# A change to a kernel

A Trainium2 kernel in raw Bass. Each change is traced through the code before it is run; then its result is given, and at the end why.

## The inputs

From the reference program:

~~~python
D_MODEL = 1024
BATCH = 1
SEQ = 512
DEPTH = 1
DEC_BATCH = 8
DEC_SEQ = 4
PAST_LEN = 4096
PAGE_SIZE = 128
HEAD_DIM = 64
MIX_WIDTH = D_MODEL
ML_WIDTH = D_MODEL // 4
ML_HEADS = ML_WIDTH // HEAD_DIM
ML_CHUNK = 64
LRU_WIDTH = D_MODEL // 4
LRU_BLOCKS = LRU_WIDTH // HEAD_DIM
LRU_C = 8.0
CONV_W = 4
NSA_WIDTH = MIX_WIDTH - ML_WIDTH - LRU_WIDTH
NSA_HEADS = NSA_WIDTH // HEAD_DIM
NSA_KV_HEADS = 2
NSA_REP = NSA_HEADS // NSA_KV_HEADS
NSA_KV_WIDTH = NSA_KV_HEADS * HEAD_DIM
CMP_BLK = 32
CMP_HID = 2 * HEAD_DIM
SLC_BLK = 64
N_SEL = 16
WINDOW = 512
WIN_QBLK = 128
SEL_QBLK = 128
FORCE_BONUS = 100.0
XA_HEADS = 4
XA_HEAD_DIM = 128
XA_INNER = XA_HEADS * XA_HEAD_DIM
N_MEM = 256
N_GROUPS = 4
EXP_PER_GROUP = 4
N_EXPERTS = N_GROUPS * EXP_PER_GROUP
EXP_FF = 256
TOP_FINE = 2
EPS = 1e-6
NEG = -1e30
IN_NAMES = ('ml_q', 'ml_k', 'ml_v', 'ml_o', 'ml_i', 'ml_f', 'lru_x', 'lru_g', 'nsa_q', 'k_cmp', 'v_cmp', 'k_slc', 'v_slc', 'k_win', 'v_win', 'nsa_gate')
~~~

The reference program's inputs, by name, type and shape:

~~~text
x_prompt: float32 [1, 512, 1024]
x_sample: float32 [8, 4, 1024]
cache_nsa_kv: float32 [1, 320, 128, 4, 2, 64]
state_nsa_win: float32 [1, 8, 512, 2, 2, 64]
state_mlstm_C: float32 [1, 8, 4, 64, 64]
state_mlstm_n: float32 [1, 8, 4, 64]
state_mlstm_m: float32 [1, 8, 4]
state_rglru_h: float32 [1, 8, 256]
state_rglru_conv: float32 [1, 8, 3, 256]
cache_mem_kv: float32 [1, 8, 256, 2, 4, 128]
page_table: int32 [8, 32]
mem_prompt: float32 [1, 256, 1024]
norm_mix: float32 [1, 1024]
w_in: float32 [1, 1024, 2848]
ml_i_bias: float32 [1, 4]
ml_f_bias: float32 [1, 4]
conv_w: float32 [1, 4, 256]
conv_b: float32 [1, 256]
lru_wa: float32 [1, 4, 64, 64]
lru_ba: float32 [1, 256]
lru_wx: float32 [1, 4, 64, 64]
lru_bx: float32 [1, 256]
lru_lambda: float32 [1, 256]
phi_w1: float32 [1, 2, 2048, 128]
phi_b1: float32 [1, 2, 128]
phi_w2: float32 [1, 2, 128, 64]
cmp_pos: float32 [1, 2, 32, 64]
mix_norm: float32 [1, 1024]
w_out: float32 [1, 1024, 1024]
norm_xa: float32 [1, 1024]
norm_mem: float32 [1, 1024]
xa_wq: float32 [1, 1024, 512]
xa_wkv: float32 [1, 1024, 1024]
xa_wo: float32 [1, 512, 1024]
norm_ffn: float32 [1, 1024]
router_gw: float32 [1, 1024, 4]
router_gb: float32 [1, 4]
router_ew: float32 [1, 1024, 16]
router_eb: float32 [1, 16]
exp_w_gate: float32 [1, 16, 1024, 256]
exp_w_up: float32 [1, 16, 1024, 256]
exp_w_down: float32 [1, 16, 256, 1024]
final_norm: float32 [1024]
~~~

## The kernel

This version passes the check below. Parts that the changes do not touch are left out, as marked.

~~~python
from contextlib import ExitStack
import numpy as np
import concourse.bass as bass
from concourse import mybir
F32 = mybir.dt.float32
I32 = mybir.dt.int32
F32R = mybir.dt.float32r
ALU = mybir.AluOpType
ACT = mybir.ActivationFunctionType
AX = mybir.AxisListType.X
P = 128
D = 1024
KT = D // P
TP = 512
NB, ST = 8, 4
TS = NB * ST
NT = TP + TS
QT = TP // P
HD = 64
MLH = 4
G, REP = 2, 4
PAGE, PAST = 128, 4096
NPB = PAST // PAGE
CT = PAST // 256
NCB = PAST // 32
PCB = TP // 32
WIN = 512
XH, XD, NM = 4, 128, 256
NE, FF = 16, 256
NOV = (2 * NT) // (P + 1)
NSL = NE + NOV
HALF = NT // 2
EPS = 1e-6
NEG = -1e30
RING = 4
# ... lines 36 to 41 left out
CONST = {}
_at = 0
for _name, _n in (("ident", P), ("ones", P), ("headones", P), ("causal", P), ("blocked", P), ("eps", 1),
# ... lines 45 to 48 left out
    if _name == "before":
        NCST = _at
    CONST[_name] = (_at, _n)
# ... lines 52 to 85 left out
    new = np.empty((32, NB, TS))
# ... lines 87 to 106 left out
    past = (slope[:, None] * (np.arange(PAST)[None, :] - qpos[:, None])).astype(np.float32)
# ... lines 108 to 112 left out
class Chain:
    def __init__(self, eng, sem, base=0):
        self.eng, self.sem, self.base, self.n = eng, sem, base, 0
    def step(self, ins):
        self.n += 1
        ins.then_inc(self.sem, 1)
        self.eng.wait_ge(self.sem, self.base + self.n)
class Semaphores:
    def __init__(self, nc):
        self.nc, self.part = nc, []
    def __call__(self, name):
        self.part.append(self.nc.alloc_semaphore(name=name))
        return self.part[-1]
    def keep(self):
        self.part = []
    def end_part(self):
        self.nc.clear_and_free_semaphores(self.part)
        self.part = []
        self.nc.all_engine_barrier()
def build(nc, I, O, K):
    with ExitStack() as ctx:
        sem = Semaphores(nc)
        def sb(name, shape, dt=F32):
            return ctx.enter_context(nc.sbuf_tensor(name, shape, dt))
        bank = [ctx.enter_context(nc.psum_tensor(f"bank{n}", [P, 512], F32)) for n in range(8)]
        gemm_big, gemm_small = bank[0:2], bank[2:4]
        work = bank[4:8]
        cst = sb("cst", [P, NCST])
# ... lines 141 to 143 left out
        yT = sb("yT", [P, KT, NT])
        memtok = sb("memtok", [P, 2, 2 * XH * XD])
        def const(name, rows=P):
            o, n = CONST[name]
            return cst[0:rows, o:o + n]
        ident = const("ident")
# ... lines 150 to 153 left out
        stage, first, dmas = {}, RING, 0
# ... lines 155 to 211 left out
        def act_copy(act, dst, par, n=NT):
# ... lines 213 to 215 left out
        def dve_copy(dve, dst, par, n=NT):
# ... lines 217 to 227 left out
        stdt = sb("stdt", [P, NT])
# ... lines 229 to 287 left out
        def store(eng, dst, src, scattered=False):
            stores[0] += 16
            return eng.dma_start(dst, src, allow_slow_non_contiguous=scattered).then_inc(out_dma, 16)
        QB = sb("QB", [P, NB, 32])
        ksn, kwn = sb("ksn", [P, TS]), sb("kwn", [P, TS])
        vnew = sb("vnew", [TS, 2, P])
        gq = sb("gq", [32, NB, 3])
# ... lines 295 to 313 left out
            turned, turned_out = sem("turned"), sem("turned_out")
# ... lines 315 to 668 left out
                        def step(x, t):
                            return x[:, k, TP:NT].rearrange("p (b t) -> p b t", t=ST)[:, :, t]
# ... lines 671 to 820 left out
                    def scores(n):
                        h, kt = steps[n]
                        k, o = h // 2, HD * (h % 2)
                        if kt == 0:
                            if h:
                                pe.wait_ge(e_ready, QT * h)
                            pe.matmul(work[0][:, 0:TP], const(f"head{h}", MLH), mx[:, 0:TP],
                                      start=True, stop=True).then_inc(mb_ready, 1)
                        if n == 0:
                            pe.wait_ge(samp_w, 1)
                        if n >= 2:
                            pe.wait_ge(w_ready, n - 1)
                        pe.matmul(work[1 + n % 2][:, 0:TP - P * kt], pT[o:o + HD, T_K + k, P * kt:P * kt + P],
                                  pT[o:o + HD, T_Q + k, P * kt:TP], start=True, stop=True).then_inc(s_ready, 1)
# ... lines 835 to 1077 left out
        with ExitStack() as c5:
# ... lines 1079 to 1091 left out
            with nc.Block() as block:
# ... lines 1093 to 1134 left out
                def _(dve):
# ... lines 1136 to 1151 left out
                    for g in range(G):
                        rows = slice(HD * g, HD * g + HD)
                        for r in range(REP):
                            at = 16 * g + ST * r
# ... lines 1156 to 1176 left out
        with ExitStack() as c6:
# ... lines 1178 to 1187 left out
            cs_mm, nchain, c_exp, pc_mm, pc_out = (
                sem(f"nsa_{n}") for n in ("cs_mm", "chain", "c_exp", "pc_mm", "pc_out"))
            s_mm, s_max, p_exp, d_ready, pt_mm, pt_out, pv_mm, y_out, pc_ready = (
# ... lines 1191 to 1193 left out
            with nc.Block() as block:
# ... lines 1195 to 1199 left out
                def _(pe):
                    pe.wait_ge(qz_zero, 1)
                    pe.wait_ge(qz_ready, 1)
                    for qt in range(QT):
                        for r in range(REP):
                            for g in range(G):
                                at = PCB * (REP * qt + r)
# ... lines 1207 to 1216 left out
                    def scores(n):
                        r, br, qt, g = steps6[n]
                        if n >= 4:
                            pe.wait_ge(s_max, n - 3)
                        pe.matmul(work[n % 4][:, 0:P * qt + P], qz[:, g, r, P * qt:P * qt + P],
                                  pT[:, (T_KS, T_KW)[br], 0:P * qt + P],
                                  start=True, stop=True).then_inc(s_mm, 1)
                    def values(n):
                        r, br, qt, g = steps6[n]
# ... lines 1226 to 1241 left out
                    for n, (r, br, qt, g) in enumerate(steps6):
# ... lines 1243 to 1246 left out
                        if n >= 2:
                            pe.wait_ge(pt_out, n - 1)
# ... lines 1249 to 1251 left out
                        mm.then_inc(pt_mm, 1)
# ... lines 1253 to 1256 left out
                def _(act):
# ... lines 1258 to 1265 left out
                    for n, (r, br, qt, g) in enumerate(steps6):
# ... lines 1267 to 1269 left out
                        act.wait_ge(pt_mm, n + 1)
                        if n >= 2:
                            act.wait_ge(pv_mm, n - 1)
                        act.activation(PT[:, n % 2, 0:L], gemm_small[n % 2][:, 0:L], ACT.Copy).then_inc(pt_out, 1)
# ... lines 1274 to 1278 left out
                    act.activation(yT[:, 7, 0:TP], gemm_big[1][:, :], ACT.Copy).then_inc(y_out, 1)
                @block.vector
                def _(dve):
# ... lines 1282 to 1286 left out
                    dve.wait_ge(cs_mm, 2)
# ... lines 1288 to 1293 left out
                    flat = sc[:, :, :, :, :].rearrange("p q g r n -> p (q g r) n")
# ... lines 1295 to 1313 left out
                    def top(n):
                        r, br, qt, g = steps6[n]
                        L = P * qt + P
                        dve.wait_ge(s_mm, n + 1)
                        if n >= 4:
                            dve.wait_ge(pt_mm, n - 3)
# ... lines 1320 to 1335 left out
        with ExitStack() as c7:
            def t7(name, shape, dt=F32):
                return c7.enter_context(nc.sbuf_tensor(name, shape, dt))
            R = 32
            w1 = [t7(f"w1s{kv}", [P, 16, P]) for kv in range(2)]
            w2 = t7("w2s", [P, 3, P])
            both = t7("both", [2 * R, PAST])
            ss, past = both[0:R, :], both[R:2 * R, :]
            sw = t7("sw", [R, WIN])
            sn = t7("sn", [R, 2, TS])
            rawc = t7("rawc", [P, CT // 2, 2, 2, P])
            kv = t7("kv", [P, CT, 2, 2, P])
            rw = t7("rw", [P, 4, 2, P])
            ZT = t7("ZTs", [P, 2, 16, G, NCB])
# ... lines 1350 to 1362 stand in the diff
            c7_const, s_w2z, s_w2 = sem("past_here"), sem("w2s_zero"), sem("phis_here")
            rawc_here = [sem(f"rawc_here{j}") for j in range(CT)]
            raw0_here = [sem(f"raw0_here{j}") for j in range(CT // 2)]
            kv_here = [sem(f"kv_here{j}") for j in range(CT // 2)]
# ... lines 1367 to 1385 stand in the diff
            def page_numbers(eng_type, b, j):
                _, page = nc.values_load_multi_w_load_instructions(
                    pages[0:1, bass.ds(b * NPB + 2 * j, 16)], engines=[eng_type],
                    min_val=0,
                    max_val=I["cache_nsa_kv"].shape[1] - 1)
                return page
            def page_half(eng, dst, page, half, kinds):
                return eng.dma_start(dst[64 * half:64 * half + 64, :, :, :].rearrange("p a c n -> p a (c n)"),
                                    cache[bass.ds(page, 1), :, :, kinds, :].rearrange(
# ... lines 1395 to 1397 left out
            def load_raw(eng, kind, here, b, tiles, turned):
                for j in tiles:
                    if j % 8 == 0:
                        page = page_numbers(kind, b, j)
                    if turned is not None:
                        eng.wait_ge(z_mm, turned + (j + 1))
                        eng.wait_ge(pg_here, 16)
                    for half in range(2):
# ... lines 1406 to 1412 stand in the diff
            def copy_z(copy, eng, b, tiles, who):
                for j in tiles:
                    if COPIER[j] != who:
                        continue
                    eng.wait_ge(z_mm, b * CT + (j + 1))
                    for g in range(G):
                        for a in range(2):
                            ins = copy(ZT[HD * a:HD * a + HD, :, :, g, 8 * j:8 * j + 8],
                                       work[j % 2][HD * g:HD * g + HD, 256 * a:256 * a + 256].rearrange(
                                           "p (v n c) -> p v c n", v=2, c=16))
                    ins.then_inc(z_out[who], 1)
            with nc.Block() as block:
                @block.sync
                def _(sp):
                    sp.dma_start(past[:, :], K["past"]).then_inc(c7_const, 16)
                    sp.wait_ge(s_w2z, 1)
                    load_phi(sp, w1, w2, s_w2)
                    sp.wait_ge(pg_here, 16)
                    def load_kv(b):
                        sp.wait_ge(o_mm, b * NPT_ + 2)
                        sp.dma_start(rw[:, :, :, :], I["state_nsa_win"][0, bass.ds(b, 1)].rearrange(
                            "b (c p) v g d -> p (b c) v (g d)", p=P)).then_inc(rw_here, 16)
# ... lines 1435 to 1441 stand in the diff
                    with sp.Fori(0, NB) as b:
                        load_kv(b)
                @block.gpsimd
                def _(pool):
                    pool.memset(w2[:, :, :], 0.0).then_inc(s_w2z, 1)
                    pool.wait_ge(pg_here, 16)
                    load_raw(pool, POOL, lambda j: rawc_here[j], 0, early, None)
                    load_raw(pool, POOL, lambda j: rawc_here[j], 1, early, 0)
                    with pool.Fori(0, NB - 2) as b:
                        load_raw(pool, POOL, lambda j: rawc_here[j], b + 1, late, b * CT)
                        load_raw(pool, POOL, lambda j: rawc_here[j], b + 2, early, b * CT + CT)
                    load_raw(pool, POOL, lambda j: rawc_here[j], NB - 1, late, (NB - 2) * CT)
# ... lines 1454 to 1464 stand in the diff
                            if j >= 2:
                                copied(pe, b, j - 2)
# ... lines 1467 to 1569 stand in the diff
                                                 work[2][:, 256 * kv_:256 * kv_ + 256], ACT.Gelu_apprx_tanh,
# ... lines 1571 to 1599 stand in the diff
                        act.wait_ge(m_ready, b * 2 + 2)
                        act.activation(sn[:, 0, :], sn[:, 0, :], ACT.Exp, bias=st[:, 4:5], accum_out=st[:, 6:7])\
                            .then_inc(e_ready, 1)
# ... lines 1603 to 1673 stand in the diff
                        dve.tensor_scalar(st[:, 7:8], st[:, 12:13], -1.0, None, ALU.mult).then_inc(m_ready, 1)
                        masked(1)
# ... lines 1676 to 1719 stand in the diff
        NR, NQ = 4 + NE, QT + 1
        rb = ctx.enter_context(nc.sbuf_tensor("rb", [P, NR], F32))
        with ExitStack() as c8:
            nparts = [c8.enter_context(nc.sbuf_tensor(n, [P, KT, NT], F32R)) for n in ("n_high", "n_low")]
# ... lines 1724 to 1737 left out
            with nc.Block() as block:
# ... lines 1739 to 1779 left out
                def _(act):
                    for k in range(KT):
                        act.activation(nT[:, k, :], yT[:, k, :], ACT.Square).then_inc(hsq, 1)
# ... lines 1783 to 1792 left out
                def _(dve):
# ... lines 1794 to 1797 left out
                    dve.reciprocal(hstd[:, :], hstd[:, :]).then_inc(hinv, 1)
                    before = x_cuts[0]
                    for k in range(KT + 2):
                        if k < KT:
                            dve.wait_ge(hspread, k + 1)
                            for i in range(2):
                                half = slice(HALF * i, HALF * i + HALF)
# ... lines 1805 to 1830 left out
            with ExitStack() as c9:
# ... lines 1832 to 1856 left out
                with nc.Block() as block:
# ... lines 1858 to 1869 left out
                    def _(pe):
# ... lines 1871 to 1877 left out
                        def scores(n):
                            h, qt = steps9[n]
                            if n >= 4:
                                pe.wait_ge(xp_exp, n - 3)
                            pe.matmul(work[n % 4][:, 0:NM], qx[:, h, P * qt:P * qt + P], KTx[:, h, :],
                                      start=True, stop=True).then_inc(xs_mm, 1)
                        def values(n):
                            h, qt = steps9[n]
                            if qt == 0 and h >= 2:
                                pe.wait_ge(xo_out, h - 1)
                            pe.wait_ge(xt_out, n + 1)
                            for c in range(2):
                                mm = pe.matmul(gemm_big[h % 2][:, P * qt:P * qt + P],
                                               memtok[:, c, 512 + P * h:512 + P * h + P],
                                               PTx[:, n % 2, P * c:P * c + P], start=(c == 0), stop=(c == 1))
                            mm.then_inc(xv_mm, 1)
# ... lines 1894 to 1912 left out
                        def turn(b):
                            pe.wait_ge(kx_here[b % 2], 16 * (b // 2 + 1))
                            if b:
                                pe.wait_ge(sk_out, 2 * b)
                            for i in range(2):
                                for h in (2 * i, 2 * i + 1):
                                    for c in range(2):
                                        at = NM * (h % 2) + P * c
                                        mm = pe.transpose(work[i][:, at:at + P], kx[:, b % 2, c, P * h:P * h + P], ident)
                                mm.then_inc(sk_mm, 1)
# ... lines 1923 to 2297 left out
                    def turned(n):
                        act.wait_ge(xt_mm, n + 1)
                        act.activation(XT[:, n % 2, 0:4, :], work[0][:, :].rearrange("p (k t) -> p k t", k=4), ACT.Copy)\
                            .then_inc(xt_act, 1)
# ... lines 2302 to 2427 left out
                    def turned(n):
                        dve.wait_ge(xt_mm, n + 1)
                        dve.tensor_copy(XT[:, n % 2, 4:8, :], work[1][:, :].rearrange("p (k t) -> p k t", k=4))\
                            .then_inc(xt_dve, 1)
# ... lines 2432 to 2491 left out
    arrays, ins = {}, {}
# ... lines 2493 to 2495 left out
        ins[name] = nc.dram_tensor(f"in_{name}", a.shape, mybir.dt.from_np(a.dtype), kind="ExternalInput").ap()
# ... lines 2497 to 2502 left out
    for name, shape in _OUTS:
# ... lines 2504 to 2507 left out
~~~

## The check

Each version is built for the chip and then run in the instruction-level simulator with its race detector on. The run must end, and the outputs must be finite and agree with the reference within bounds. A version can fail by a data race, a semaphore race, a deadlock, NaN or inf, wrong values, a read of memory that it has not written, or a refusal by the build. The simulator fills memory that was never written with NaN and refuses most reads of bytes that still belong to an earlier tile.

## Change 1, to the kernel above

~~~diff
--- before.py
+++ after.py
@@ -1350,13 +1350,12 @@
             hid = t7("hids", [P, 2, G, NCB])
             kc = t7("kcs", [P, NCB])
             vc = t7("vcs", [NCB, P])
-            Qb = t7("Qb", [P, R])
             KTb = t7("KTb", [P, 2, 512])
-            PTs = t7("PTs", [P, 2, 512])
+            PTs, PT0 = t7("PTs", [P, 2, 8 * R]), t7("PT0", [P, 3 * R])
             pn = t7("pn", [R, NCB])
             sel = t7("sel", [R, 4, 65])
             top8 = t7("top8", [R, 2, 8])
-            bnb = stdt[0:R, NB * NPB:NB * NPB + TS + 1]
+            bnb = stdt[0:R, NB * NPB:NB * NPB + 1]
             st = t7("st", [R, 18])
             Os = t7("Os", [R, P])
             rawc2 = ring[:, :, :, :].rearrange("p u k n -> p (u k n)").rearrange("p (j a c n) -> p j a c n", a=2, c=2, n=P)
@@ -1367,19 +1366,18 @@
             rw_here = sem("rw_here")
             z_mm, h_mm, h_ready, kc_mm, kc_out = (sem(f"s_{n}") for n in ("z_mm", "h_mm", "h", "kc_mm", "kc_out"))
             z_out = [sem(f"s_z_out{n}") for n in ("a", "v")]
-            qb_ready, cs_mm, pn_exp, pn_sub, pn_ready, imp_mm = (
-                sem(f"s_{n}") for n in ("qb", "cs_mm", "pn_exp", "pn_sub", "pn", "imp_mm"))
+            cs_mm, pn_exp, pn_sub, pn_ready, imp_mm, imp_out = (
+                sem(f"s_{n}") for n in ("cs_mm", "pn_exp", "pn_sub", "pn", "imp_mm", "imp_out"))
             kt_mm, kt_out, sl_mm, sl_out = (
                 sem(f"s_{n}") for n in ("kt_mm", "kt_out", "sl_mm", "sl_out"))
             m_ready, e_ready, pt_mm, pt_out, o_mm, o_ready, ot_mm, chain7 = (
                 sem(f"s_{n}") for n in ("m", "e", "pt_mm", "pt_out", "o_mm", "o", "ot_mm", "chain"))
             NKT = CT // 2 + 1
-            NPT_ = 10
-            CH = 33
+            NPT_ = 6
             def settled(dve):
-                dve.memset(bnb[:, TS:TS + 1], 0.0)
-            def settled_pe(pe, n=0, sem_=None):
-                ins = pe.transpose(work[3][:, 384:512], ident, ident)
+                dve.memset(bnb[:, 0:1], 0.0)
+            def settled_pe(pe, n=0, sem_=None, bank_=gemm_small[1]):
+                ins = pe.transpose(bank_[:, 0:P], ident, ident)
                 if n:
                     ins.then_inc(sem_, n)
             cache = I["cache_nsa_kv"][0].rearrange("n (p a) c g d -> n p a c (g d)", a=2)
@@ -1406,7 +1404,17 @@
                         page_half(eng, raw_slot(j), page[2 * (j % 8) + half], half, slice(0, 2)).then_inc(here(j), 16)
             early, late = range(CT // 2), range(CT // 2, CT)
             SP, POOL = mybir.EngineType.SP, mybir.EngineType.Pool
-            COPIER = [0] * 13 + [1] * 3
+            COPIER = [0, 1, 0, 0, 1, 0, 0, 1, 0, 1, 0, 0, 1, 0, 1, 0]
+            def probs(n):
+                if n == 0:
+                    return [(pn[:, :], vc[:, :], 0, P), (sn[:, 1, :], vnew[:, 1, :], 2, TS), (sn[:, 0, :], vnew[:, 0, :], 1, TS)]
+                if n == 1:
+                    return [(sw[:, P * i:P * i + P], rw[:, i, 1, :], 2, P) for i in range(4)]
+                return [(ss[:, 256 * j + a:256 * j + 256:2], kv[:, j, a, 1, :], 1, P)
+                        for j in range(4 * n - 8, 4 * n - 4) for a in range(2)]
+            def o_at(br):
+                at = P * (0, 2, 1)[br]
+                return work[3][0:R, at:at + P]
             def copied(eng, b, j):
                 who = COPIER[j]
                 eng.wait_ge(z_out[who], b * COPIER.count(who) + (COPIER[:j].count(who) + 1))
@@ -1435,7 +1443,7 @@
                         for j in range(CT):
                             if j % 8 == 0:
                                 page = page_numbers(SP, b, j)
-                            sp.wait_ge(o_mm, b * NPT_ + (3 + j // 2))
+                            sp.wait_ge(o_mm, b * NPT_ + (3 + j // 4))
                             for half in range(2):
                                 page_half(sp, kv[:, j, :, :, :], page[2 * (j % 8) + half], half, slice(2, 4)).then_inc(kv_here[j // 2], 16)
                     load_raw(sp, SP, lambda j: raw0_here[j - CT // 2], 0, late, None)
@@ -1454,11 +1462,11 @@
                 @block.tensor
                 def _(pe):
                     pe.wait_ge(s_w2, 80)
-                    def turn_raw(b, tiles, first=False):
+                    def turn_raw(b, tiles):
                         for j in tiles:
                             if j in early:
                                 pe.wait_ge(rawc_here[j], b * 32 + 32)
-                            elif first:
+                            elif b == 0:
                                 pe.wait_ge(raw0_here[j - CT // 2], 32)
                             else:
                                 pe.wait_ge(rawc_here[j], b * 32)
@@ -1467,103 +1475,127 @@
                             for i in range(4):
                                 mm = pe.transpose(work[j % 2][:, P * i:P * i + P], raw_slot(j)[:, i // 2, i % 2, :], ident)
                             mm.then_inc(z_mm, 1)
-                    settled_pe(pe, NPT_, o_mm)
-                    turn_raw(0, range(CT), True)
-                    def batch(b, more):
+                    def hide(b):
                         for who in range(2):
                             pe.wait_ge(z_out[who], b * COPIER.count(who) + COPIER.count(who))
                         hidden(pe, w1, ZT, NCB, work[2]).then_inc(h_mm, 1)
-                        pe.wait_ge(qb_ready, b + 1)
-                        def keys(n):
-                            if n < CT // 2:
-                                pe.wait_ge(kv_here[n], b * 64 + 64)
-                            else:
-                                pe.wait_ge(rw_here, b * 16 + 16)
-                            if n >= 2:
-                                pe.wait_ge(kt_out, b * NKT + (n - 1))
-                            for i in range(4):
-                                src = kv[:, 2 * n + i // 2, i % 2, 0, :] if n < CT // 2 else rw[:, i, 0, :]
-                                mm = pe.transpose(gemm_small[n % 2][:, P * i:P * i + P], src, ident)
-                            mm.then_inc(kt_mm, 1)
-                        def scores(n):
-                            pe.wait_ge(kt_out, b * NKT + (n + 1))
-                            if n >= 2:
-                                pe.wait_ge(sl_out, b * NKT + (n - 1))
-                            pe.matmul(gemm_big[n % 2][0:R, :], Qb[:, :], KTb[:, n % 2, :],
-                                      start=True, stop=True).then_inc(sl_mm, 1)
-                        keys(0)
-                        keys(1)
+                    def compressed_keys(b):
                         pe.wait_ge(h_ready, b + 1)
+                        if b:
+                            pe.wait_ge(sl_out, b * NKT)
                         for g in range(G):
-                            pe.matmul(work[3][:, 0:NCB], w2[:, g, :], hid[:, 0, g, :], start=(g == 0), stop=(g == 1))
+                            pe.matmul(gemm_big[0][:, 0:NCB], w2[:, g, :], hid[:, 0, g, :], start=(g == 0), stop=(g == 1))
                         for g in range(G):
-                            mm = pe.matmul(work[3][:, P + HD * g:P + HD * g + HD], hid[:, 1, g, :], w2[:, 2, 0:HD],
+                            mm = pe.matmul(gemm_big[0][:, P + HD * g:P + HD * g + HD], hid[:, 1, g, :], w2[:, 2, 0:HD],
                                            start=True, stop=True)
                         mm.then_inc(kc_mm, 1)
-                        scores(0)
+                    def compressed_scores(b):
                         pe.wait_ge(kc_out, b + 1)
-                        pe.matmul(work[2][0:R, 0:NCB], Qb[:, :], kc[:, :], start=True, stop=True)
+                        pe.matmul(gemm_big[1][0:R, 0:NCB], QB[:, b, :], kc[:, :], start=True, stop=True)
                         for i, new in enumerate((ksn, kwn)):
-                            mm = pe.matmul(work[2][0:R, P * (2 + i):P * (2 + i) + TS], Qb[:, :], new[:, :],
+                            mm = pe.matmul(gemm_big[1][0:R, P * (2 + i):P * (2 + i) + TS], QB[:, b, :], new[:, :],
                                            start=True, stop=True)
                         mm.then_inc(cs_mm, 1)
-                        for n in range(1, NKT):
-                            if n + 1 < NKT:
-                                keys(n + 1)
-                            if n == 4:
-                                pe.wait_ge(pn_ready, b + 1)
-                            scores(n)
-                            if n == 4:
-                                pe.matmul(work[2][0:R, P:2 * P], const("grp", R), pn[:, :],
-                                          start=True, stop=True).then_inc(imp_mm, 1)
-                            if more:
-                                turn_raw(b + 1, [n - 1])
+                    def importance(b):
+                        pe.wait_ge(pn_ready, b + 1)
+                        pe.matmul(gemm_big[1][0:R, P:2 * P], const("grp", R), pn[:, :], start=True, stop=True)\
+                            .then_inc(imp_mm, 1)
+                    def keys(b, n):
+                        if n < CT // 2:
+                            pe.wait_ge(kv_here[n], b * 64 + 64)
+                        else:
+                            pe.wait_ge(rw_here, b * 16 + 16)
+                        if n >= 2:
+                            pe.wait_ge(kt_out, b * NKT + n - 1)
+                        elif b:
+                            pe.wait_ge(kt_out, b * NKT)
+                        for i in range(4):
+                            src = kv[:, 2 * n + i // 2, i % 2, 0, :] if n < CT // 2 else rw[:, i, 0, :]
+                            mm = pe.transpose(gemm_small[n % 2][:, P * i:P * i + P], src, ident)
+                        mm.then_inc(kt_mm, 1)
+                    def scores(b, n):
+                        pe.wait_ge(kt_out, b * NKT + n + 1)
+                        if n >= 2:
+                            pe.wait_ge(sl_out, b * NKT + n - 1)
+                        elif n == 0:
+                            pe.wait_ge(imp_out, b + 1)
+                        pe.matmul(gemm_big[n % 2][0:R, :], QB[:, b, :], KTb[:, n % 2, :],
+                                  start=True, stop=True).then_inc(sl_mm, 1)
+                    def turn(b, n):
+                        if n == 2:
+                            pe.wait_ge(e_ready, b * 2 + 2)
+                            settled_pe(pe)
+                        for i, (src, _, _, m) in enumerate(probs(n)):
+                            mm = pe.transpose(work[n % 2][0:m, R * i:R * i + R], src, ident[0:R, 0:R])
+                        mm.then_inc(pt_mm, 1)
+                    def values(b, n):
+                        pe.wait_ge(pt_out, b * NPT_ + n + 1)
+                        for i, (_, val, br, m) in enumerate(probs(n)):
+                            if (n, i) == (0, 2):
+                                continue
+                            left = PT0[0:m, R * i:R * i + R] if n == 0 else PTs[0:m, n % 2, R * i:R * i + R]
+                            if (n, i) == (2, 0):
+                                _, new, _, rows = probs(0)[2]
+                                pe.matmul(o_at(1), PT0[0:rows, 2 * R:3 * R], new, start=True, stop=False)
+                            mm = pe.matmul(o_at(br), left, val, start=(n == 0),
+                                           stop=(n, i) in ((0, 0), (1, 3), (NPT_ - 1, 7)))
+                        mm.then_inc(o_mm, 1)
+                    def turn_out(b):
+                        pe.wait_ge(o_ready, b + 1)
+                        settled_pe(pe, bank_=work[2])
+                        pe.transpose(work[3][:, 3 * P:3 * P + R], Os[:, :], ident[0:R, 0:R]).then_inc(ot_mm, 1)
+                    settled_pe(pe, NPT_, o_mm)
+                    turn_raw(0, range(CT))
+                    hide(0)
+                    compressed_keys(0)
+                    keys(0, 0)
+                    compressed_scores(0)
+                    keys(0, 1)
+                    importance(0)
+                    for b in range(NB):
+                        more = b + 1 < NB
+                        for n in range(NKT):
+                            if 1 <= n and n + 1 < NKT:
+                                keys(b, n + 1)
+                            scores(b, n)
+                            if n == 0 and b:
+                                turn_out(b - 1)
+                            if more and n < CT // 2:
+                                turn_raw(b + 1, [2 * n, 2 * n + 1])
                         if more:
-                            turn_raw(b + 1, range(NKT - 1, CT))
-                        groups7 = [[(pn[:, :], vc[:, :], 0, P)] +
-                                   [(sn[:, i, :], vnew[:, i, :], 1 + i, TS) for i in range(2)]]
-                        groups7 += [[(sw[:, P * i:P * i + P], rw[:, i, 1, :], 2, P) for i in range(4)]]
-                        flat = [(ss[:, 256 * j + a:256 * j + 256:2], kv[:, j, a, 1, :], 1, P)
-                                for j in range(CT) for a in range(2)]
-                        groups7 += [flat[4 * i:4 * i + 4] for i in range(8)]
-                        o_bank = [work[3][0:R, 0:P], gemm_small[0][0:R, 0:P], gemm_small[1][0:R, 0:P]]
-                        opened = set()
-                        def turn(n):
-                            for i, (src, _, _, m) in enumerate(groups7[n]):
-                                mm = pe.transpose(work[n % 2][0:m, P * i:P * i + R], src, ident[0:R, 0:R])
-                            mm.then_inc(pt_mm, 1)
-                        def values(n):
-                            pe.wait_ge(pt_out, b * NPT_ + (n + 1))
-                            for i, (_, val, br, m) in enumerate(groups7[n]):
-                                last = (n, i) in ((0, 0), (1, 3), (9, 3))
-                                mm = pe.matmul(o_bank[br], PTs[0:m, n % 2, P * i:P * i + R], val,
-                                               start=(br not in opened), stop=last)
-                                opened.add(br)
-                            mm.then_inc(o_mm, 1)
-                        if more:
+                            hide(b + 1)
                             copied(pe, b + 1, CT - 2)
                             copied(pe, b + 1, CT - 1)
                         pe.wait_ge(e_ready, b * 2 + 1)
                         settled_pe(pe)
-                        turn(0)
-                        for n in range(1, NPT_):
-                            turn(n)
-                            if n == 1:
-                                pe.wait_ge(e_ready, b * 2 + 2)
-                            values(n - 1)
-                        values(NPT_ - 1)
-                        pe.wait_ge(o_ready, b + 1)
-                        settled_pe(pe)
-                        pe.transpose(work[3][:, 256:256 + R], Os[:, :], ident[0:R, 0:R]).then_inc(ot_mm, 1)
-                    with pe.Fori(0, NB - 1) as b:
-                        batch(b, True)
-                    batch(NB - 1, False)
+                        turn(b, 0)
+                        turn(b, 1)
+                        values(b, 0)
+                        turn(b, 2)
+                        values(b, 1)
+                        if more:
+                            compressed_keys(b + 1)
+                        turn(b, 3)
+                        values(b, 2)
+                        if more:
+                            compressed_scores(b + 1)
+                        turn(b, 4)
+                        values(b, 3)
+                        turn(b, 5)
+                        if more:
+                            importance(b + 1)
+                        values(b, 4)
+                        if more:
+                            keys(b + 1, 0)
+                        values(b, 5)
+                        if more:
+                            keys(b + 1, 1)
+                    turn_out(NB - 1)
                 @block.scalar
                 def _(act):
                     def copy(dst, src):
                         return act.activation(dst, src, ACT.Copy)
-                    copy_z(copy, act, 0, range(CT), 0)
-                    def batch(b, more):
+                    def compressed(b):
                         act.wait_ge(h_mm, b + 1)
                         for kv_ in range(2):
                             ins = act.activation(hid[:, kv_, :, :].rearrange("p g n -> p (g n)"),
@@ -1571,29 +1603,36 @@
                                                  bias=hb[:, kv_:kv_ + 1])
                         ins.then_inc(h_ready, 1)
                         act.wait_ge(kc_mm, b + 1)
-                        act.activation(kc[:, :], work[3][:, 0:NCB], ACT.Copy)
-                        act.activation(vc[:, :], work[3][:, P:2 * P], ACT.Copy).then_inc(kc_out, 1)
-                        def keys_out(n):
-                            act.wait_ge(kt_mm, b * NKT + (n + 1))
-                            if n >= 2:
-                                act.wait_ge(sl_mm, b * NKT + (n - 1))
-                            if n < CT // 2:
-                                dst = KTb[:, n % 2, :].rearrange("q (j p a) -> q j a p", j=2, a=2)
-                                src = gemm_small[n % 2][:, :].rearrange("q (j a p) -> q j a p", j=2, a=2)
-                            else:
-                                dst, src = KTb[:, n % 2, :], gemm_small[n % 2][:, :]
-                            act.activation(dst, src, ACT.Copy).then_inc(kt_out, 1)
-                        keys_out(0)
-                        keys_out(1)
+                        act.activation(kc[:, :], gemm_big[0][:, 0:NCB], ACT.Copy)
+                        if b:
+                            act.wait_ge(o_mm, b * NPT_ + 1)
+                        act.activation(vc[:, :], gemm_big[0][:, P:2 * P], ACT.Copy).then_inc(kc_out, 1)
                         act.wait_ge(pn_sub, b + 1)
                         act.activation(pn[:, :], pn[:, :], ACT.Exp, bias=st[:, 1:2], accum_out=st[:, 2:3])\
                             .then_inc(pn_exp, 1)
-                        for n in range(2, NKT):
-                            keys_out(n)
+                    def keys_out(b, n):
+                        act.wait_ge(kt_mm, b * NKT + n + 1)
+                        if n >= 2:
+                            act.wait_ge(sl_mm, b * NKT + n - 1)
+                        elif b:
+                            act.wait_ge(sl_mm, b * NKT)
+                        if n < CT // 2:
+                            dst = KTb[:, n % 2, :].rearrange("q (j p a) -> q j a p", j=2, a=2)
+                            src = gemm_small[n % 2][:, :].rearrange("q (j a p) -> q j a p", j=2, a=2)
+                        else:
+                            dst, src = KTb[:, n % 2, :], gemm_small[n % 2][:, :]
+                        act.activation(dst, src, ACT.Copy).then_inc(kt_out, 1)
+                    copy_z(copy, act, 0, range(CT), 0)
+                    compressed(0)
+                    keys_out(0, 0)
+                    keys_out(0, 1)
+                    for b in range(NB):
+                        more = b + 1 < NB
+                        for n in range(2, NKT + 1):
                             if more:
-                                copy_z(copy, act, b + 1, [n - 2], 0)
-                        if more:
-                            copy_z(copy, act, b + 1, range(NKT - 2, 13), 0)
+                                copy_z(copy, act, b + 1, [2 * n - 4, 2 * n - 3], 0)
+                            if n < NKT:
+                                keys_out(b, n)
                         act.wait_ge(m_ready, b * 2 + 1)
                         act.activation(sw[:, :], sw[:, :], ACT.Exp, bias=st[:, 7:8], accum_out=st[:, 8:9])
                         act.activation(sn[:, 1, :], sn[:, 1, :], ACT.Exp, bias=st[:, 7:8], accum_out=st[:, 9:10])
@@ -1603,71 +1642,114 @@
                         act.activation(ss[:, :], ss[:, :], ACT.Exp, bias=st[:, 4:5], accum_out=st[:, 5:6])\
                             .then_inc(e_ready, 1)
                         if more:
-                            copy_z(copy, act, b + 1, range(13, CT), 0)
-                    with act.Fori(0, NB - 1) as b:
-                        batch(b, True)
-                    batch(NB - 1, False)
+                            compressed(b + 1)
+                            keys_out(b + 1, 0)
+                            keys_out(b + 1, 1)
                 @block.vector
                 def _(dve):
-                    copy_z(dve.tensor_copy, dve, 0, range(CT), 1)
-                    def batch(b, more):
-                        c = Chain(dve, chain7, b * CH)
-                        dve.tensor_copy(Qb[:, :], QB[:, bass.ds(b, 1), :].rearrange("p a q -> p (a q)"))\
-                            .then_inc(qb_ready, 1)
+                    c = Chain(dve, chain7)
+                    def compressed_scores(b):
                         dve.wait_ge(cs_mm, b + 1)
+                        if b:
+                            dve.wait_ge(pt_mm, b * NPT_ - NPT_ + 1)
                         settled(dve)
-                        c.step(dve.tensor_tensor_reduce(pn[:, :], work[2][0:R, 0:NCB], const("bcmp", R), 1.0, -3e38,
+                        c.step(dve.tensor_tensor_reduce(pn[:, :], gemm_big[1][0:R, 0:NCB], const("bcmp", R), 1.0, -3e38,
                                                         ALU.add, ALU.max, st[:, 0:1]))
                         dve.tensor_scalar(st[:, 1:2], st[:, 0:1], -1.0, None, ALU.mult).then_inc(pn_sub, 1)
-                        c.step(dve.tensor_copy(bnb[:, 0:TS], cst[0:R, bass.ds(b * TS + CONST["bnew"][0], TS)]))
                         settled(dve)
                         for i in range(2):
                             ins = dve.tensor_tensor_reduce(
-                                sn[:, i, :], work[2][0:R, P * (2 + i):P * (2 + i) + TS],
-                                bnb[:, 0:TS], 1.0, -3e38, ALU.add, ALU.max,
+                                sn[:, i, :], gemm_big[1][0:R, P * (2 + i):P * (2 + i) + TS],
+                                const("bnew", R)[:, TS * b:TS * b + TS], 1.0, -3e38, ALU.add, ALU.max,
                                 st[:, 10 + i:11 + i])
                         c.step(ins)
-                        def raw_out(n):
-                            if more:
-                                copy_z(dve.tensor_copy, dve, b + 1, [n - 1], 1)
-                        def masked(half):
-                            part = ss[:, 2048 * half:2048 * half + 2048].rearrange("p (n k) -> p n k", k=64)
-                            settled(dve)
-                            c.step(dve.tensor_tensor_reduce(
-                                part, part, sel[:, 3, 32 * half:32 * half + 32].unsqueeze(2).to_broadcast([R, 32, 64]),
-                                1.0, -3e38, ALU.add, ALU.max, st[:, 16 + half:17 + half]))
-                        def scores_out(n):
-                            dve.wait_ge(sl_mm, b * NKT + (n + 1))
-                            if n < CT // 2:
-                                dst, table = ss[:, 512 * n:512 * n + 512], past[:, 512 * n:512 * n + 512]
-                            else:
-                                dst, table = sw[:, :], const("bwin", R)
-                            dve.tensor_tensor(dst, gemm_big[n % 2][0:R, :], table, ALU.add).then_inc(sl_out, 1)
-                        dve.wait_ge(c7_const, 16)
-                        scores_out(0)
+                    def normalize(b):
                         dve.wait_ge(pn_exp, b + 1)
                         c.step(dve.reciprocal(st[:, 3:4], st[:, 2:3]))
                         dve.tensor_scalar(pn[:, :], pn[:, :], st[:, 3:4], None, ALU.mult).then_inc(pn_ready, 1)
-                        for n in range(1, 5):
-                            scores_out(n)
-                            raw_out(n)
+                    def select(b):
                         dve.wait_ge(imp_mm, b + 1)
-                        two = work[2][0:R, P:2 * P].rearrange("p (n a) -> p n a", a=2)
+                        two = gemm_big[1][0:R, P:2 * P].rearrange("p (n a) -> p n a", a=2)
                         c.step(dve.tensor_copy(sel[:, 3, 0:64], two[:, :, 1]))
-                        c.step(dve.tensor_tensor(sel[:, 0, 0:64], two[:, :, 0], sel[:, 3, 0:64], ALU.add))
+                        dve.tensor_tensor(sel[:, 0, 0:64], two[:, :, 0], sel[:, 3, 0:64], ALU.add).then_inc(imp_out, 1)
+                        dve.wait_ge(imp_out, b + 1)
                         c.step(dve.memset(sel[:, 0, 64:65], 0.0))
                         c.step(dve.tensor_tensor(sel[:, 0, :], sel[:, 0, :], const("bonus", R), ALU.add))
-                        for i in range(2):
-                            settled(dve)
-                            c.step(dve.max(top8[:, i, :], sel[:, i, :]))
-                            settled(dve)
-                            c.step(dve.match_replace(sel[:, i + 1, :], top8[:, i, :], sel[:, i, :], -3e38))
+                    def select_top(i):
+                        settled(dve)
+                        c.step(dve.max(top8[:, i, :], sel[:, i, :]))
+                        settled(dve)
+                        c.step(dve.match_replace(sel[:, i + 1, :], top8[:, i, :], sel[:, i, :], -3e38))
+                    def select_mask():
                         c.step(dve.tensor_scalar(sel[:, 3, :], sel[:, 2, :], -1e38, NEG, ALU.is_gt, ALU.mult))
-                        for n in range(5, NKT):
-                            scores_out(n)
-                            raw_out(n)
-                            if n == 6:
+                    def masked(half):
+                        part = ss[:, 2048 * half:2048 * half + 2048].rearrange("p (n k) -> p n k", k=64)
+                        settled(dve)
+                        c.step(dve.tensor_tensor_reduce(
+                            part, part, sel[:, 3, 32 * half:32 * half + 32].unsqueeze(2).to_broadcast([R, 32, 64]),
+                            1.0, -3e38, ALU.add, ALU.max, st[:, 16 + half:17 + half]))
+                    def scores_out(b, n):
+                        dve.wait_ge(sl_mm, b * NKT + n + 1)
+                        if b and n == 0:
+                            dve.wait_ge(pt_mm, b * NPT_)
+                        if n < CT // 2:
+                            dst, table = ss[:, 512 * n:512 * n + 512], past[:, 512 * n:512 * n + 512]
+                        else:
+                            dst, table = sw[:, :], const("bwin", R)
+                        dve.tensor_tensor(dst, gemm_big[n % 2][0:R, :], table, ALU.add).then_inc(sl_out, 1)
+                    def turned(b, n):
+                        dve.wait_ge(pt_mm, b * NPT_ + n + 1)
+                        if n == 0:
+                            if b:
+                                dve.wait_ge(o_mm, b * NPT_ + 3)
+                            dve.tensor_copy(PT0[:, 0:R], work[0][:, 0:R])
+                            dve.tensor_copy(PT0[0:TS, R:3 * R], work[0][0:TS, R:3 * R]).then_inc(pt_out, 1)
+                        else:
+                            k = R * len(probs(n))
+                            if b or n >= 3:
+                                dve.wait_ge(o_mm, (b + 1) * NPT_ + n - 1)
+                            dve.tensor_copy(PTs[:, n % 2, 0:k], work[n % 2][:, 0:k]).then_inc(pt_out, 1)
+                    def scales(b):
+                        dve.wait_ge(e_ready, b * 2 + 2)
+                        c.step(dve.tensor_tensor(st[:, 5:6], st[:, 5:6], st[:, 6:7], ALU.add))
+                        c.step(dve.tensor_tensor(st[:, 8:9], st[:, 8:9], st[:, 9:10], ALU.add))
+                        c.step(dve.reciprocal(st[:, 5:6], st[:, 5:6]))
+                        c.step(dve.reciprocal(st[:, 8:9], st[:, 8:9]))
+                        c.step(dve.tensor_tensor(st[:, 5:6], st[:, 5:6], gq[:, b, 1:2], ALU.mult))
+                        c.step(dve.tensor_tensor(st[:, 8:9], st[:, 8:9], gq[:, b, 2:3], ALU.mult))
+                    def merge(b):
+                        dve.wait_ge(o_mm, b * NPT_ + 2 * NPT_)
+                        c.step(dve.tensor_scalar(Os[:, :], o_at(0), gq[:, b, 0:1], None, ALU.mult))
+                        c.step(dve.scalar_tensor_tensor(out=Os[:, :], in0=o_at(1), scalar=st[:, 5:6],
+                                                        in1=Os[:, :], op0=ALU.mult, op1=ALU.add))
+                        dve.scalar_tensor_tensor(out=Os[:, :], in0=o_at(2), scalar=st[:, 8:9],
+                                                 in1=Os[:, :], op0=ALU.mult, op1=ALU.add).then_inc(o_ready, 1)
+                    def place(b):
+                        dve.wait_ge(ot_mm, b + 1)
+                        for g in range(G):
+                            rows = slice(HD * g, HD * g + HD)
+                            dve.tensor_copy(
+                                yT[rows, 4:8, TP + b * ST:TP + b * ST + ST],
+                                work[3][rows, 3 * P + 16 * g:3 * P + 16 * g + 16].rearrange("p (r t) -> p r t", r=REP))
+                    copy_z(dve.tensor_copy, dve, 0, range(CT), 1)
+                    compressed_scores(0)
+                    normalize(0)
+                    select(0)
+                    select_top(0)
+                    select_top(1)
+                    select_mask()
+                    dve.wait_ge(c7_const, 16)
+                    for b in range(NB):
+                        more = b + 1 < NB
+                        for n in range(NKT):
+                            scores_out(b, n)
+                            if n == 1 and b:
+                                place(b - 1)
+                            if n == 4:
+                                dve.wait_ge(sl_out, b * NKT + 4)
                                 masked(0)
+                            if more and n < CT // 2:
+                                copy_z(dve.tensor_copy, dve, b + 1, [2 * n, 2 * n + 1], 1)
                         dve.wait_ge(sl_out, b * NKT + NKT)
                         c.step(dve.tensor_reduce(st[:, 12:13], sw[:, :], AX, ALU.max))
                         c.step(dve.tensor_tensor(st[:, 12:13], st[:, 12:13], st[:, 11:12], ALU.max))
@@ -1676,44 +1758,24 @@
                         c.step(dve.tensor_tensor(st[:, 13:14], st[:, 16:17], st[:, 17:18], ALU.max))
                         c.step(dve.tensor_tensor(st[:, 13:14], st[:, 13:14], st[:, 10:11], ALU.max))
                         dve.tensor_scalar(st[:, 4:5], st[:, 13:14], -1.0, None, ALU.mult).then_inc(m_ready, 1)
+                        scales(b)
+                        turned(b, 0)
+                        turned(b, 1)
+                        turned(b, 2)
                         if more:
-                            copy_z(dve.tensor_copy, dve, b + 1, range(NKT - 1, CT), 1)
-                        for n in range(NPT_):
-                            dve.wait_ge(pt_mm, b * NPT_ + (n + 1))
-                            k, m = (3, TS) if n == 0 else (4, P)
-                            src = work[n % 2][:, :].rearrange("p (k c) -> p k c", k=4)
-                            dst = PTs[:, n % 2, :].rearrange("p (k c) -> p k c", k=4)
-                            if n == 0:
-                                dve.tensor_copy(dst[:, 0, 0:R], src[:, 0, 0:R])
-                                dve.tensor_copy(dst[0:TS, 1:3, 0:R], src[0:TS, 1:3, 0:R]).then_inc(pt_out, 1)
-                            else:
-                                dve.tensor_copy(dst[:, :, 0:R], src[:, :, 0:R]).then_inc(pt_out, 1)
-                        c.step(dve.tensor_tensor(st[:, 5:6], st[:, 5:6], st[:, 6:7], ALU.add))
-                        c.step(dve.tensor_tensor(st[:, 8:9], st[:, 8:9], st[:, 9:10], ALU.add))
-                        dve.reciprocal(st[:, 5:6], st[:, 5:6])
-                        c.step(dve.reciprocal(st[:, 8:9], st[:, 8:9]))
-                        gates = gq[:, bass.ds(b, 1), :].rearrange("p a c -> p (a c)")
-                        c.step(dve.tensor_copy(st[:, 13:16], gates))
-                        dve.tensor_tensor(st[:, 5:6], st[:, 5:6], st[:, 14:15], ALU.mult)
-                        c.step(dve.tensor_tensor(st[:, 8:9], st[:, 8:9], st[:, 15:16], ALU.mult))
-                        dve.wait_ge(o_mm, b * NPT_ + 2 * NPT_)
-                        c.step(dve.tensor_scalar(Os[:, :], work[3][0:R, 0:P], st[:, 13:14], None, ALU.mult))
-                        c.step(dve.scalar_tensor_tensor(out=Os[:, :], in0=gemm_small[0][0:R, 0:P], scalar=st[:, 5:6],
-                                                        in1=Os[:, :], op0=ALU.mult, op1=ALU.add))
-                        dve.scalar_tensor_tensor(out=Os[:, :], in0=gemm_small[1][0:R, 0:P], scalar=st[:, 8:9],
-                                                 in1=Os[:, :], op0=ALU.mult, op1=ALU.add).then_inc(o_ready, 1)
-                        dve.wait_ge(ot_mm, b + 1)
-                        for g in range(G):
-                            rows = slice(HD * g, HD * g + HD)
-                            dve.tensor_copy(
-                                yT[rows, 4:8, bass.ds(b * ST + TP, ST)],
-                                work[3][rows, 256 + 16 * g:272 + 16 * g].rearrange("p (r t) -> p r t", r=REP))
-                        assert c.n <= CH
-                        while c.n < CH:
-                            c.step(dve.tensor_copy(st[:, 0:1], st[:, 1:2]))
-                    with dve.Fori(0, NB - 1) as b:
-                        batch(b, True)
-                    batch(NB - 1, False)
+                            compressed_scores(b + 1)
+                        turned(b, 3)
+                        turned(b, 4)
+                        if more:
+                            normalize(b + 1)
+                        turned(b, 5)
+                        if more:
+                            select(b + 1)
+                            select_top(0)
+                            select_top(1)
+                            select_mask()
+                        merge(b)
+                    place(NB - 1)
         sem.end_part()
         def tile_of(x, it, u):
             return x[:, bass.ds(it * RING + u, 1), :].rearrange("p a n -> p (a n)")
~~~

### Trace

1. The diff in order.
- Tiles: `Qb` goes; `PTs` shrinks to [P,2,256]; `PT0` [P,96] is new; `bnb` becomes one column of `stdt`.
- Semaphores: `qb_ready` goes and `imp_out` comes. `NPT_` goes from 10 to 6, and `CH` goes.
- `settled_pe` takes a bank, with `gemm_small[1]` as default.
- `COPIER` interleaves 10 zeros and 6 ones. `probs` and `o_at` are new, with all three outputs in `work[3]`.
- The SP wait for `kv` becomes `3 + j // 4`.
- PE, ACT and DVE: the loops are unrolled in Python, and the compressed stage of batch b+1 overlaps the values of batch b.

2. `settled`: `bnb` spans `NB*NPB` to `NB*NPB+1`, one column (256), and the memset hits `bnb[:, 0:1]`. `bnb` is no longer read as a table, because `const("bnew", R)[:, TS*b:...]` replaces it. The old code indexed `cst` from the same base with the same stride, so the slice matches.

3. SP's `kv` wait against the values groups. `probs(n)` for n=2..5 reads j in 4n-8..4n-5, so tile j is read by group 2+j//4. The PE primes `o_mm` by 6. Loading batch b needs batch b-1's group 2+j//4 done: 6 + 6(b-1) + 3 + j//4 = 6b+3+j//4. This matches. `rw` is read by group 1 and needs 6b+2, which also matches. Each group's keys were transposed earlier on the same in-order PE. The increment of 6 on the priming transpose precedes everything.

4. Is `load_kv` for b=0 free to pass? It needs `o_mm` ≥ 2..6, which priming supplies. SP keeps its Fori with register waits, and the other engines are unrolled; the semaphores are monotonic.

5. Raw-tile flow. `turn_raw(b, tiles)` now picks `raw0_here` on `b == 0`, and otherwise `rawc_here[j] >= b*32` for late tiles. Late tiles' first rawc load is for batch 1, so b*32 fits. The pool waits on `z_mm`, whose count per batch is still CT. Order within a batch is 2n, 2n+1 for n<8, which covers 0..15.

6. `ZT` reuse. `copy_z` for b+1 writes `ZT` after `z_mm`, and `hidden` of batch b read it earlier. `hide(b)` precedes `turn_raw(b+1)` on the PE, and matmuls complete in order, so a wait on `z_mm` for b+1 implies that hidden is done. `work[2]` written by `hide(b+1)` was read by ACT's Gelu for b. PE awaited `h_ready` in `compressed_keys(b)`. `turn_out(b-1)` writes `settled_pe` into `work[2]` during batch b's n=0, after Gelu for b was awaited. That is ordered.

7. `work[0]`/`work[1]`: `turn(b,0)` follows `copied` 14 and 15. Copier for 14 is 1 and for 15 is 0. Tile 14 is the last of copier 1 and 15 the last of copier 0, and `hide(b+1)` awaited all. For b=7, z tiles of batch 7 were awaited in `hide(7)`, then the bank was used by turns of batch 6. `turn(7,0)` writes `work[0]`: DVE read it in `turned(6,4)`, awaited by `values(6,4)` on `pt_out`. For n≥2, `turn(b,2)` writes `work[0]` after `values(b,0)` waited `pt_out` 6b+1. `turn(b,3)` follows `values(b,1)`; `turn(b,5)` follows `values(b,3)`. For the next batch's `turn_raw`, j=0 has no `copied`, yet `values(b,5)` waited `pt_out` for all.

8. `turn_raw(b+1)` bank `work[1]` against copies: `copied(pe, b, j-2)` uses counts of the new `COPIER`, in index order on each engine. DVE and ACT copy 2n, 2n+1 in order. ACT at loop n in 2..9 copies 2n-4, 2n-3, covering 0..15.

9. `gemm_big[0]`: `compressed_keys(b+1)` waits `sl_out` (b+1)*9, so the scores are read. `kc_out` frees it: `scores(b+1,0)` runs after `compressed_scores`, which waits `kc_out`. `gemm_big[1]`: `compressed_scores` writes after score 7 is read, likewise covered. `importance` writes columns 128..255 of the bank while DVE may read `sn` columns. `pn_ready` follows the `sn` chain step, so it is ordered. `scores(b,1)` writes `gemm_big[1]` after `scores(b,0)` waited `imp_out`. `imp_out` comes from the second read; the first is a stepped read before it.

10. `select`: `sel[:,0,0:64]` increments `imp_out`, DVE waits `imp_out` b+1, then the memset and the bonus add run. All are ordered. `sel[:,3]` was read by `masked(1)` earlier, in a step.

11. `gemm_small[1]`: `settled_pe(pe)` writes it before turn(b,0) and turn(b,2). The last user is keys n=7, read by ACT's `keys_out(7)`; `scores(b,7)` waited `kt_out`. `keys(b+1,1)` waits `kt_out` (b+1)*9. The first `settled_pe` precedes the block's loads. Closed.

12. The `work[3]` accumulation is the suspicious spot. `o_at`: br0 at 0, br2 at 128, br1 at 256; turn-out at 384..415. With `start=True` in one bank, each start clears bits of the whole bank on quadrant 0 (the PSUM page of the Trainium skill), data untouched. `values(b,0)`: i=0 writes br0 with start and stop, a complete group. i=1 writes br2 with `start=(n==0)` True; its bits are then set and br0 is finished. (0,2) is skipped. `values(b,1)`: br2, four with start False, accumulating, stop at (1,3). Then (2,0): br1 start True clears bits, but br2 is complete; then `kv` terms with start False, n=2..5, stop at (5,7). Never two open groups. Other matmuls interleave only in other banks.

13. Does the previous `work[3]` get read before `values(b+1,0)`? `merge(b)` reads before `o_ready` b+1, and `turn_out(b)` on the PE waits that in batch b+1's n=0. `turn_out` writes columns 384..415 on all partitions. `place(b)` reads it on DVE after `ot_mm`, and `values(b+1,0)` on PE needs `pt_out` from `turned(b+1,0)`, which is later on DVE than `place`. The read is a plain VectorE copy without its own increment, but later chain steps follow. Does completion follow? The Trainium skill states VectorE's queue is strict FIFO, and `place`'s last copy precedes `pt_out`. `Os` rewritten by `merge(b+1)` follows the PE transpose by `ot_mm`.

14. `PT0` reuse: it is read by (2,0) in `values(b,2)`; the next write in `turned(b+1,0)` waits `o_mm` (b+1)*6+3, i.e. priming 6 + 6b + 3, which is batch b's group 2 done. Right. `PTs`: `turned(b,n)` waits (b+1)*6+n-1, meaning group n-2 of b done. For n=1, (b+1)*6 means all of the previous batch, including group 5. For n=2 it means group 0 done; group 4 earlier. b=0 with n=1,2 has no reader.

15. `PTs` copies are all P partitions, k=128 for n=1 and 256 otherwise; turns write exactly these (m=P for all). `PT0` columns 32..95 are copied on TS=32 rows. Written before read.

16. `vc` rewrite: ACT waits `o_mm` b*6+1 for batch b: priming plus b-1's group 0. Correct. `kc` is read by compressed scores of b-1, long before `kc_mm` on the PE. `pn` rewrite by DVE `compressed_scores(b)` waits `pt_mm` 6(b-1)+1; `importance(b-1)` earlier on PE. `sn` index 0 and 1 are in `turn(b,0)`, yet sn[0] needs `e_ready` b*2+2?

17. `turn(b,0)` transposes `sn[:,0,:]` after waiting only `e_ready` ≥ b*2+1. The order of ACT is: sw Exp, sn[1] Exp with an increment somewhere (lines left out of the hunk), then `m_ready` b*2+2, sn[0] Exp and ss Exp. The printed kernel lines show `act.wait_ge(m_ready, b*2+2)`, sn[0] Exp `.then_inc(e_ready, 1)`. The earlier printed lines give that as the first increment of the batch, and the `ss` Exp as the second. So 2b+1 already covers sn[0], and on ScalarE's strict FIFO the `sw` and sn[1] Exps before it. `ss` is awaited by 2b+2 in `turn(b,2)`. The question is answered by that order.

18. Score-tile reuse: `scores_out(b,0)` waits `pt_mm` 6b, so `ss` and `sw` of b-1 have been turned. `compressed_scores(b+1)` waits `pt_mm` 6b+1, so `sn` and `pn` of b have been turned.

19. Statistics in `st`: `scales(b)` steps each dependent pair and waits `e_ready` 2b+2. The compressed stage of b+1 uses columns 0..3, 10 and 11, while `merge(b)` uses 5 and 8. Columns 10 and 11 were consumed by stepped operations before `m_ready`. ACT rewrites 5 and 8 only after the next `m_ready`, which DVE issues after `merge`. `masked(0)` waits `sl_out` 9b+4, the first four writes, exactly its 2048 columns.

20. Progress for a middle batch. PE `compressed_scores(b+1)` needs `kc_out`; ACT needs `o_mm` 6(b+1)+1, given by `values(b,0)`. DVE then meets `cs_mm` after `turned(b,2)`, and PE's `values(b,2)` needs only that. `importance(b+1)` needs `pn_ready`, which DVE issues after `turned(b,4)`; that needs `values(b,2)`, already issued. `values(b,5)` needs `turned(b,5)`, after `normalize`. `keys(b+1,0)` needs tiles 0 and 1, freed by group 2. `merge` follows `select`, whose `imp_mm` is earlier on PE. In the loop, PE's tile 2 waits for tile 0, which ACT copies before `keys_out(b,2)`. The last batch skips every `more` branch on all three engines alike. No cycle appears.

21. Operand legality: `merge` takes one PSUM input with SBUF at partition 0; `place` keeps rows equal on both sides. `gq` and `QB` are indexed statically.

22. Weighing: the riskiest new access is three outputs sharing `work[3]`. It closes because br0 stops at (0,0), br2 at (1,3), and br1 opens only at (2,0), while `turn_out` waits `o_ready`. The other new reuses each have a matching wait value. The forecast is that the version passes, with residual doubt in the left-out lines.

Verdict before the run: it passes the check (chance of passing: 82 in 100).

### Result

The version passed the check. It also gave the right result on a Trainium2 chip.

## Why change 1 passed

A near version failed with a data race:

~~~text
RaceCondition: Single-core race (core 0)
READ(both) without proper synchronization with prior op WRITE(both) which is DVE instruction #784, but this READ is only synchronized with DVE instructions through #783.
Prior Instruction I-9373 : DVE TensorTensor wait:S[s_sl_mm]>=4 out=[dt.float32@both_set+1536:[[4096, 32], [1, 512]]] in=[dt.float32@bank1_set:[[512, 32], [1, 512]], dt.float32@both_set+132608:[[4096, 32], [1, 512]]] op=AluOpType.add  update:S[s_sl_out]++1
[cut]
~~~

From that version to this one:

~~~diff
--- before.py
+++ after.py
@@ -1747,4 +1747,5 @@
                                 place(b - 1)
                             if n == 4:
+                                dve.wait_ge(sl_out, b * NKT + 4)
                                 masked(0)
                             if more and n < CT // 2:
~~~

`masked(0)` reads columns 0 to 2047 of `ss`, which `scores_out` writes for n=0 to 3. This change moves it from n=6 to n=4 and moves the selection steps ahead of the loop.

Without its own wait, the only cover at n=4 is indirect. `scores_out(b, 4)` waits for `sl_mm`, and the PE's `scores(b, 4)` had waited only for `sl_out` at `b * NKT + n - 1`, which is 3 for b=0. That covers the writes n=0, 1 and 2.

The near version's message names the fourth: a DVE add that waits `S[s_sl_mm]>=4` and writes 512 columns at `both_set+1536`, which is n=3 of batch 0. The message cuts off before the reader; it is `masked(0)`, the first read of these columns after that write, and the added wait stands directly before it.

`dve.wait_ge(sl_out, b * NKT + 4)` closes this. In the earlier kernel, n=6 gave `sl_out` 5 through `scores(6)`, and the selection's `c.step` waits also lay in between. The deciding rule comes from the message and agrees with the Trainium skill's VectorE page: order on the engine alone does not make a same-engine read after write safe. That page also reports that one intervening DVE op removed the stale read, so harm on a chip is unclear (not run).

The trace in hindsight. The forecast was right. Step 19 decided it: "waits `sl_out` 9b+4, the first four writes, exactly its 2048 columns" recounts correctly, 4 × 512 = 2048. The step did not say why the wait is needed.

Step 11 is false in "The first `settled_pe` precedes the block's loads": it follows `pe.wait_ge(s_w2, 80)`, so the phi load is before it. The `rw` and `kv` loads, which wait on `o_mm`, and the raw loads that wait on `z_mm` come after it.

Step 4 is false in "the other engines are unrolled": PE, ACT and DVE are, but the Pool engine keeps `with pool.Fori(0, NB - 2) as b:`. Its conclusion stands, since the semaphore counts only rise.

Step 17 is false in "with an increment somewhere (lines left out of the hunk)": the printed sn[1] Exp has no increment, and the batch's two `e_ready` increments are on the sn[0] and `ss` Exps. Its conclusion stands.

The result settles the doubt over `work[3]` in steps 12 and 22.

To carry over. When a read of several earlier same-engine results is moved earlier in a loop, recount which writes the remaining waits, including those through another engine, still cover, and look for a direct wait on the last one.
